# A change to a kernel

A Trainium2 kernel in Tile. Each change is traced through the code before it is run; then its result is given, and at the end why.

## The inputs

From the reference program:

~~~python
D_MODEL = 1024
BATCH = 1
SEQ = 128
DEPTH = 2
DEC_BATCH = 1
DEC_SEQ = 512
PAST_LEN = 128
GRID_W = 64
N_AB = (DEPTH + 1) // 2
N_C = DEPTH // 2
MLA_HEADS = 8
QK_NOPE_DIM = 64
QK_ROPE_DIM = 32
V_HEAD_DIM = 64
Q_LORA_RANK = 384
KV_LORA_RANK = 256
ROPE_BASE = 10000.0
ROPE_AXIS_DIM = QK_ROPE_DIM // 2
Q_BLOCK = 128
ATTN_SCALE = (QK_NOPE_DIM + QK_ROPE_DIM) ** -0.5
GMLP_GROUPS = 8
GMLP_CHUNK = 128
GMLP_WIDTH = D_MODEL // 2
GMLP_GROUP_DIM = GMLP_WIDTH // GMLP_GROUPS
QA_END = Q_LORA_RANK
KVA_END = QA_END + KV_LORA_RANK
KPE_END = KVA_END + QK_ROPE_DIM
IN_AB = KPE_END + 2 * GMLP_WIDTH
MIX_AB = MLA_HEADS * V_HEAD_DIM + GMLP_WIDTH
POOL_WINDOWS = (2, 4, 8, 16)
POOL_GROUP_DIM = D_MODEL // len(POOL_WINDOWS)
D_FF = 4 * D_MODEL
N_MOD = 6
EPS = 1e-6
kernel_name = 'hybrid_mla_gmlp_pool_diffusion_step'
_first_inputs = setup_inputs
_narrow_inputs = setup_inputs
~~~

The reference program's inputs, by name, type and shape:

~~~text
x_prompt: float32 [1, 128, 1024]
x_sample: float32 [1, 512, 1024]
cache_ckv: float32 [1, 1, 128, 256]
cache_kpe: float32 [1, 1, 128, 32]
c: float32 [1, 1024]
c_ctx: float32 [1024]
w_mod: float32 [2, 1024, 6144]
b_mod: float32 [2, 6144]
norm1_g: float32 [2, 1024]
norm2_g: float32 [2, 1024]
w_in_ab: float32 [1, 1024, 1696]
q_a_g: float32 [1, 384]
kv_a_g: float32 [1, 256]
w_q_b: float32 [1, 384, 768]
w_kv_b: float32 [1, 256, 1024]
gmlp_v_g: float32 [1, 512]
w_spatial: float32 [1, 8, 128, 128]
b_spatial: float32 [1, 8, 128]
w_out_ab: float32 [1, 1024, 1024]
w_pool: float32 [1, 4, 256, 256]
pool_scale: float32 [1, 1024]
w_ff1: float32 [2, 1024, 4096]
w_ff2: float32 [2, 4096, 1024]
final_g: float32 [1024]
~~~

## The kernel

This version passes the check below. Parts that the changes do not touch are left out, as marked.

~~~python
from contextlib import ExitStack
import numpy as np
import concourse.bass as bass
import concourse.tile as tile
from concourse import mybir
from concourse._compat import with_exitstack
from concourse.masks import make_identity
F32 = mybir.dt.float32
F32R = mybir.dt.float32r
AF = mybir.ActivationFunctionType
ALU = mybir.AluOpType
AX = mybir.AxisListType
PSUM = bass.MemoryType.PSUM
DRAM = bass.MemoryType.DRAM
D = 1024
KD = D // 128
NS, NP = 512, 128
T = NS + NP
NT = T // 128
NH = 8
NOPE, ROPE, VD = 64, 32, 64
# ... lines 22 to 28 left out
EPS = 1e-6
SCALE = float((NOPE + ROPE) ** -0.5)
PAD = 8
HW = 340
RAWB = 5
POOL_AT = 5
# ... lines 35 to 40 stand in the diff
def segs(c):
    out = []
    if c[0] < NS:
        out.append((c[0], min(c[1], NS), 0))
    if c[1] > NS:
        out.append((max(c[0], NS), c[1], 1))
# ... lines 47 to 50 left out
class Background:
    def __init__(self):
        self.q = []
    def add(self, g):
        self.q.append(g)
    def step(self, n=1):
        while n > 0 and self.q:
# ... lines 58 to 61 left out
            except StopIteration:
                self.q.pop(0)
# ... lines 64 to 66 left out
class Weights:
    def __init__(self, nc, raw):
        self.nc, self.raw = nc, raw
        self.items, self.loaded, self.done = [], 0, 0
        self.raw_live, self.raw_cap, self.tiles, self.live, self.cap = 0, RAWB, {}, 0, 0
        self.raws = {}
        self.slots = None
        self.caps = {}
# ... lines 75 to 80 stand in the diff
    def loads(self):
        while self.loaded < len(self.items):
            key, loads, size, use = self.items[self.loaded]
            self.raw_cap = self.caps.get(key, self.raw_cap)
            if self.raw_live + len(loads) > self.raw_cap:
                return
            ts = []
            for src, shape in loads:
                t = self.raw.tile([128, 1024], F32, tag="raw", name="raw")
# ... lines 90 to 93 left out
                self.nc.sync.dma_start(out=v, in_=src)
                ts.append(t)
# ... lines 96 to 98 left out
    def pump(self, n=1):
        if self.skip:
            self.skip = False
            return
        while n > 0 and self.done < len(self.items):
            key, loads, size, use = self.items[self.done]
            own = self.own.get(key)
            if use is None and own is None and self.live >= self.cap or key == self.hold:
                return
            self.loads()
            if self.done not in self.raws:
                return
            ts = self.raws.pop(self.done)
            if use is None:
                if own is None:
                    w = self.slots.tile([128, 2, 1024], F32R, tag="w", name="w")
                    self.live += 1
                else:
# ... lines 117 to 123 stand in the diff
                rest = None
            else:
                rest = use(ts)
            self.done += 1
            for f in self.later:
                f[0] -= 1
            self.flush(0)
            if rest:
                self.skip = False
                d = self.done
                self.pump()
                rest()
                self.skip = self.done > d
            self.used(len(loads))
            n -= 1
# ... lines 139 to 146 left out
    def need(self, key):
        while key not in self.tiles:
            self.skip = False
            d = self.done
            self.pump(1)
            assert self.done > d, (key, self.items[self.done][0], self.live)
        return self.tiles[key]
    def free(self, key):
        del self.tiles[key]
        self.live -= key not in self.own
@with_exitstack
def body(ctx, tc, a):
    nc = tc.nc
    mm = nc.tensor.matmul
    act = nc.scalar.activation
    vec = nc.vector
    enter = ctx.enter_context
    enter(tc.manual_schedule())
    def pool(name, bufs, side=None, space=None):
        kw = {"reuse_waits": "tile"}
        if side:
            kw["side"] = side
        if space is not None:
            kw["space"] = space
        s = ExitStack()
        p = s.enter_context(tc.tile_pool(name=name, bufs=bufs, **kw))
        return p, s
    const, s_const = pool("const", 1)
    hp, s_hp = pool("hp", 16)
    xp, s_xp = pool("xp", 2)
    rawp, s_raw = pool("rawp", RAWB)
    sc, s_sc = pool("sc", 5)
    dr, s_dr = pool("dr", 1, space=DRAM)
    psa, s_psa = pool("psa", 1, space=PSUM)
    st = Weights(nc, rawp)
    bg = Background()
    def hl(hi, lo, src):
        act(out=hi, in_=src, func=AF.Copy)
        vec.tensor_tensor(out=lo, in0=src, in1=hi.bitcast(F32), op=ALU.subtract)
    NV = a["vecs"].shape[1]
    vecs = const.tile([128, NV], F32, name="vecs")
    cvec = const.tile([128, KD, 2], F32, name="cvec")
    nc.scalar.dma_start(out=cvec, in_=a["cvec"])
    nc.scalar.dma_start(out=vecs, in_=a["vecs"])
    ident = const.tile([128, 128], F32, name="ident")
    make_identity(nc, ident)
    ones = const.tile([128, 1], F32, name="ones")
    nc.gpsimd.memset(ones, 1.0)
    eps = const.tile([128, 1], F32, name="eps")
    nc.gpsimd.memset(eps, EPS)
# ... lines 197 to 205 left out
    sl = const.tile([128, KD, 2], F32, name="sl")
    act(out=sl, in_=cvec, func=AF.Exp, scale=-1.0)
    vec.tensor_scalar(out=sl, in0=sl, scalar1=1.0, scalar2=None, op0=ALU.add)
    vec.reciprocal(sl, sl)
    cs = const.tile([128, KD, 32], F32, name="cs")
    nc.gpsimd.memset(cs, 0.0)
    vec.tensor_tensor(out=cs[:, :, 0:2], in0=cvec, in1=sl, op=ALU.mult)
    modc = {}
    mod_ps = {}
    def mod_use(l, g, k):
        def use(ts):
            if k == 0:
                mod_ps[l, g] = psa.tile([128, 512], F32, tag="mod", name="mod_ps")
            ps = mod_ps[l, g]
            for j in range(4):
                mm(
# ... lines 222 to 226 left out
                    tile_position=(0, 32 * j),
# ... lines 228 to 231 left out
    def mod_end(l, g):
        ps = mod_ps.pop((l, g))
        row = sc.tile([128, 512], F32, tag="modrow", name="modrow", bufs=1)
        vec.tensor_copy(row, ps)
        pt = psa.tile([128, 4, 4, 32], F32, tag="mod", name="mod_pt")
        for i in range(4):
            nc.tensor.transpose(
                pt[:, i, :, :].rearrange("p j c -> p (j c)"), row[:, i * 128:(i + 1) * 128], ident
            )
        m = const.tile([128, 4, 4, 2], F32, name=f"mod{l}{g}")
        b = V["b_mod", l][:, 16 * g:16 * g + 16].rearrange("p (j i) -> p j i", j=4)
        for c in range(2):
            vec.tensor_tensor(
                out=m[:, :, :, c], in0=pt[:, :, :, c].rearrange("p i j -> p j i"), in1=b, op=ALU.add
# ... lines 246 to 249 left out
    def mod_done(l, j, m):
        modc[l, j] = m
        if j == 1 or j == 4:
            gain = V["n1" if j == 1 else "n2", l]
            s = const.tile([128, 8, 2], F32, name=f"s{l}{j}")
# ... lines 255 to 259 left out
        if l == 1 and j == 2:
            gp = const.tile([128, 8, 2], F32, name="gp")
            vec.tensor_tensor(
                out=gp, in0=m, in1=V["pool_scale"].unsqueeze(2).to_broadcast([128, 8, 2]), op=ALU.mult
            )
            vec.tensor_scalar(out=gp[:, 0:2], in0=gp[:, 0:2], scalar1=0.5, scalar2=None, op0=ALU.mult)
            modc[l, j, "p"] = gp
    sel = const.tile([128, 2], F32, name="sel")
# ... lines 268 to 273 stand in the diff
    rows0 = {}
    def mod0_rows(ts, f):
        half = slice(256 * (f % 2), 256 * (f % 2) + 256)
        ps = mod0_ps[:, half]
        for h in range(2):
            for j in range(4):
                mm(
# ... lines 281 to 285 left out
                    tile_position=(0, 32 * j),
                )
        rows0[f] = mod0_row[:, half]
        vec.tensor_copy(rows0[f], ps)
    def mod0_cols(f, p):
        row = rows0.pop(f)
        for i in range(2):
            mm(p[:, 2 * i:2 * i + 2], lhsT=row[:, tok(i)], rhs=sel, start=True, stop=True)
# ... lines 294 to 300 left out
    def add_mod(l, g, ks=range(KD)):
        for k in ks:
            w = a["w_mod"][l, k * 128:(k + 1) * 128, :]
            st.add(
                ("mod", l, g, k),
# ... lines 306 to 311 left out
    def vmod_use(l, j, k):
        def use(ts):
            if k == 0:
                mod_ps[l, j] = [rawp.tile([128, 1024], F32, tag="raw", name=f"acc{c}") for c in range(2)]
            acc, raw = mod_ps[l, j], ts[0]
            w = [cs[:, k, c:c + 1] for c in range(2)]
            if k == 0:
                vec.tensor_scalar(out=acc[0], in0=raw, scalar1=w[0], scalar2=None, op0=ALU.mult)
            else:
                vec.scalar_tensor_tensor(out=acc[0], in0=raw, scalar=w[0], in1=acc[0], op0=ALU.mult, op1=ALU.add)
            if k == KD - 1:
                st.later += [[VM_LAG[0], lambda: vmod_sum(l, j)], [VM_LAG[1], lambda: vmod_end(l, j)]]
            def rest():
                act(out=raw if k else acc[1], in_=raw, func=AF.Copy, scale=w[1])
                if k:
                    nc.gpsimd.tensor_tensor(out=acc[1], in0=acc[1], in1=raw, op=ALU.add)
            return rest
        return use
    def vmod_sum(l, j):
        acc = mod_ps.pop((l, j))
        ps = psa.tile([128, 512], F32, tag="mod", name="mod_ps")
        for q in range(4):
            mm(
                ps[32 * q:32 * q + 32, :], lhsT=one, rhs=acc[q % 2][:, 512 * (q // 2):512 * (q // 2) + 512],
                start=True, stop=True, tile_position=(0, 32 * q),
            )
        row = sc.tile([128, 512], F32, tag="modrow", name="modrow", bufs=1)
        vec.tensor_copy(row, ps)
        mod_ps[l, j] = row
    def vmod_end(l, j):
        row = mod_ps.pop((l, j))
        pt = psa.tile([128, 4, 4, 32], F32, tag="mod", name="vmod_pt")
        for i in range(4):
            nc.tensor.transpose(pt[:, i, :, :].rearrange("p q n -> p (q n)"), row[:, tok(i)], ident)
        m = const.tile([128, 8, 2], F32, name=f"mod{l}{j}")
        for h in range(2):
            b = V["b_mod", l][:, 8 * j + 4 * h:8 * j + 4 * h + 4]
            vec.tensor_tensor(
                out=m[:, 4 * h:4 * h + 4, :], in0=pt[:, :, 2 * h:2 * h + 2, 0],
# ... lines 351 to 353 left out
    def vmods(l):
        for j in range(6):
            for k in range(KD):
                w = a["w_mod"][l, k * 128:(k + 1) * 128, j * 1024:(j + 1) * 1024]
                yield ("mod", l, j, k), [(w, (1024,))], 0, vmod_use(l, j, k)
            yield None
    def tok(t):
        return slice(t * 128, (t + 1) * 128)
    def rows(w, k0, nk, c0, n):
        return w[k0 * 128:(k0 + nk) * 128, c0:c0 + n].rearrange("(k p) n -> p k n", p=128)
# ... lines 364 to 373 left out
    for nm, c0 in (("v", 1184), ("u", 672)):
        for k in range(0, KD, 2):
            st.add((nm, k), [(rows(w_in, k, 2, c0, GW), (2, GW))], 1024)
    for k in range(3):
        st.add(("wq", k), [(a["w_qx"][k * 128:(k + 1) * 128, :], (1024,))], 1024)
    st.add(("ws",), [(a["w_sp"], (1024,))], 1024)
    for k in range(2):
        st.add(("wkv", k), [(a["w_kvx"][k * 128:(k + 1) * 128, :], (1024,))], 1024)
    add_mod(0, 1)
    add_mod(0, 2)
    st.hold = ("mod", 0, 1, 0)
# ... lines 385 to 399 left out
    for l in range(2):
        add_w1(l, 0)
        vm = vmods(1)
        for b in range(1, NFB + 1):
            n0 = len(st.items)
# ... lines 405 to 407 left out
            if l == 0:
                ws, st.items[n0:] = st.items[n0:], []
                for i, w in enumerate(ws):
                    st.items.append(w)
                    v = next(vm, None) if VM_AT[0] <= 8 * b + i < VM_AT[1] else None
                    if v:
                        st.items.append(v)
                        st.caps.setdefault(v[0], RAWB - 2)
    def new_x():
        hs = [xp.tile([128, 4, T], F32, tag="X", name=f"x{i}") for i in range(2)]
        return [hs[k // 4][:, k % 4, :] for k in range(KD)], hs
    x, xh = new_x()
# ... lines 420 to 426 stand in the diff
    junk = tq.rearrange("p a t -> p (a t)")[:, 0:1024]
    xr = right.tile([128, KD, T], F32, tag="vn", name="xr")
    xts = xr.rearrange("p k t -> p (k t)").rearrange("p (t n) -> p t n", t=NT)
    for t in range(NT):
        xt = xts[:, t, :]
        nc.sync.dma_start(out=xt, in_=a["x"][tok(t), :])
        act(out=junk, in_=xt, func=AF.Square, accum_out=ssx[:, t:t + 1])
        for q in range(2):
            pt = psp.tile([128, 4, 128], F32, tag="z", name="xt_ps")
            for i in range(4):
                nc.tensor.transpose(pt[:, i, :], xt[:, tok(4 * q + i)], ident)
            vec.tensor_copy(xh[q][:, :, tok(t)], pt)
    st.loads()
    def rsqrt_cols(ss, n, dim, nm, scale=1.0):
        y, t, v = (sc.tile([128, 8], F32, tag="m", name=nm + i, bufs=10)[:, 0:n] for i in "ytv")
        vec.tensor_scalar(out=v, in0=ss, scalar1=1.0 / dim, scalar2=EPS, op0=ALU.mult, op1=ALU.add)
        act(out=y, in_=v, func=AF.Sqrt)
        vec.reciprocal(y, y)
        vec.tensor_tensor(out=t, in0=y, in1=v, op=ALU.mult)
        vec.scalar_tensor_tensor(out=t, in0=t, scalar=-0.5, in1=y, op0=ALU.mult, op1=ALU.mult)
        vec.scalar_tensor_tensor(out=y, in0=t, scalar=1.5, in1=y, op0=ALU.add, op1=ALU.mult)
        if scale != 1.0:
            vec.tensor_scalar(out=y, in0=y, scalar1=scale, scalar2=None, op0=ALU.mult)
        return y
    def subtiles(c):
        n = c[1] - c[0]
        out = [(o, 0) for o in range(0, n - 127, 128)]
        if n % 128:
            out.append((n - 128, 128 - n % 128))
        return out
    def spread(R, y, c):
        for j, (o, skip) in enumerate(subtiles(c)):
            mm(
# ... lines 460 to 462 left out
    class Norm:
        n_made = 0
        def __init__(self, x, c, eng=None):
# ... lines 466 to 469 left out
            self.seen, self.last = 0, []
            self.nm = f"nrm{Norm.n_made}"
            self.psum = lambda: psa.tile([128, 512], F32, tag="a", name="R_ps")
        def new(self, nm):
            return sc.tile([128, 332], F32, tag="n", name=nm)[:, 0:self.n]
        def square(self, k):
            if self.pairs is None:
                q = self.new("sq")
            else:
                if self.seen % 2 == 0:
                    self.pairs.append(new_hc("sq").bitcast(F32))
# ... lines 481 to 486 left out
            elif self.seen < KD - 1:
                self.wait.append(q)
                if self.eng is nc.gpsimd:
                    self.add()
            else:
                self.last.append(q)
# ... lines 493 to 496 left out
        def rest(self):
# ... lines 498 to 501 left out
            for j, (o, _) in enumerate(sub):
                for i, q in enumerate([self.acc] + self.last):
                    mm(cols[:, j:j + 1], lhsT=q[:, o:o + 128], rhs=ones, start=(i == 0), stop=(i == 2))
# ... lines 505 to 513 left out
    def norm_h(N, s, sh, H):
# ... lines 515 to 517 left out
        for k in range(KD + 1):
            if k < KD:
                t = N.new("ht")
                ts.append(t)
                H.append(new_hc(f"h{k}"))
                for c0, c1, m in segs(c):
                    v = slice(c0 - c[0], c1 - c[0])
                    vec.scalar_tensor_tensor(
                        out=t[:, v], in0=x[k][:, c0:c1], scalar=s[:, k, m:m + 1], in1=N.R[:, v],
# ... lines 527 to 529 left out
            if k:
                for c0, c1, m in segs(c):
                    v = slice(c0 - c[0], c1 - c[0])
                    vec.scalar_tensor_tensor(
                        out=H[k - 1][:, 1, v], in0=ts[k - 1][:, v], scalar=sh[:, k - 1, m:m + 1],
                        in1=H[k - 1][:, 0, v].bitcast(F32), op0=ALU.add, op1=ALU.subtract,
# ... lines 536 to 541 stand in the diff
    C0 = ((0, 332), (332, T))
    vec.tensor_reduce(
        out=sel, in_=ident.rearrange("p (j q) -> p q j", j=4)[:, 0:2, :], op=ALU.add, axis=AX.X
    )
    vec.tensor_scalar(out=b1, in0=V["b_mod", 0][:, 8:16], scalar1=1.0, scalar2=None, op0=ALU.add)
    rx = rsqrt_cols(ssx, NT, D, "rx")
    Rx = psa.tile([128, 512], F32, tag="a", name="Rx_ps")
    spread(Rx, rx, (0, NS))
    misc = psp.tile([128, 512], F32, tag="z", name="misc_ps")
    spread(misc[:, 0:NP], rx[:, 4:], (NS, T))
    H = [(new_h(f"hh{k}"), new_h(f"hl{k}")) for k in range(KD)]
    s, sh = modc[0, 1, "s"], modc[0, 0]
    def first_h(k):
        for c0, c1, m, R in ((0, NS, 0, Rx), (NS, T, 1, misc[:, 0:NP])):
            hi, lo = (t[:, c0:c1] for t in H[k])
            xv, b = xr[:, k, c0:c1], sh[:, k, m:m + 1]
            vec.scalar_tensor_tensor(
                out=xv, in0=x[k][:, c0:c1], scalar=s[:, k, m:m + 1], in1=R, op0=ALU.mult, op1=ALU.mult
            )
            act(out=hi, in_=xv, func=AF.Identity, bias=b)
# ... lines 562 to 564 left out
    def low(k, m):
        c0, c1 = (0, NS) if m == 0 else (NS, T)
        vec.scalar_tensor_tensor(
            out=H[k][1][:, c0:c1], in0=xr[:, k, c0:c1], scalar=sh[:, k, m:m + 1],
            in1=H[k][0][:, c0:c1].bitcast(F32), op0=ALU.add, op1=ALU.subtract,
        )
    def mm3(ps, st_, mv, first, last):
        mm(ps, lhsT=st_[0], rhs=mv[0], start=first, stop=False)
        mm(ps, lhsT=st_[0], rhs=mv[1], start=False, stop=False)
        mm(ps, lhsT=st_[1], rhs=mv[0], start=False, stop=last)
    def z_block(nm, items, n, pre=None):
        ps = [psp.tile([128, 512], F32, tag="z", name=f"{nm}_ps") for _ in range(NT)]
        for k0, nk in items:
            w = st.need((nm, k0))
            for k in range(k0, k0 + nk):
# ... lines 580 to 582 left out
                for t in range(NT):
                    mm3(
                        ps[t][:, 0:n],
                        (H[k][0][:, tok(t)], H[k][1][:, tok(t)]),
# ... lines 587 to 593 left out
            if k0 != items[-1][0]:
                st.pump(2)
        return ps
    gkv = right.tile([128, RKV], F32, name="gkv")
    kcs = right.tile([128, 2, NS // 128, ROPE], F32, name="kcs")
    kpe = right.tile([128, 6, ROPE], F32, name="kpe")
    ps_kv = [psp.tile([128, 512], F32, tag="z", name="kv_ps") for _ in range(NT)]
    def kv_step(k):
# ... lines 602 to 605 left out
        for t in range(NT):
            mm3(
                ps_kv[t][:, 0:n],
                (H[k][0][:, tok(t)], H[k][1][:, tok(t)]),
# ... lines 610 to 615 left out
    st.pump(2)
    for f in range(KD + KV_LAG):
        if f < KD:
            if f < KD - 1:
                while f + 1 not in rows0:
                    st.pump()
# ... lines 622 to 651 left out
        vec.tensor_tensor(out=rot[:, 0], in0=kpe[:, 1:5, :], in1=kcs[:, 0], op=ALU.mult)
# ... lines 653 to 657 left out
        vec.tensor_tensor(out=kpe[:, 1:5, :], in0=rot[:, 0], in1=rot[:, 1], op=ALU.add)
# ... lines 659 to 674 left out
    def ckv_post():
        for j in range(6):
# ... lines 677 to 679 left out
            hi = ckvT[0][:, :, tok(j)]
# ... lines 681 to 687 left out
    for k0 in range(0, KD, 2):
        w = st.need(("qa", k0))
        for k in (k0, k0 + 1):
            o = (k - k0) * RQ
            for m in range(3):
                for c in C0:
# ... lines 694 to 703 left out
        if k0 < KD - 2:
            st.pump(2)
    bg.drain()
    ug = [xp.tile([128, NT, GW], F32, tag="X", name=f"ug{i}") for i in range(2)]
    ssq = ug[0].rearrange("p t n -> p (t n)")[:, 0:T]
    qs = ug[1].rearrange("p t n -> p (t n)")[:, 0:3 * T].rearrange("p (m n) -> p m n", m=3)
    for m in range(3):
        for c in C0:
            dst, p = qs[:, m, c[0]:c[1]], ps_qa[m, c][:, 0:c[1] - c[0]]
            if c is C0[0]:
                act(out=dst, in_=p, func=AF.Copy)
            else:
                vec.tensor_copy(dst, p)
    def qa_post():
        for m in range(3):
            g = V["q_a_g"][:, m:m + 1]
            act(out=qaT[0][:, m, :], in_=qs[:, m, :], func=AF.Copy, scale=g)
# ... lines 721 to 725 left out
            vec.scalar_tensor_tensor(
                out=qaT[1][:, m, :], in0=qs[:, m, :], scalar=g, in1=qaT[0][:, m, :].bitcast(F32),
                op0=ALU.mult, op1=ALU.subtract,
# ... lines 729 to 731 left out
        p = psa.tile([128, 512], F32, tag="a", name="ssq_ps")
        for t in range(NT):
            mm(p[:, t:t + 1], lhsT=ssq[:, tok(t)], rhs=ones, start=True, stop=True)
        rq = rsqrt_cols(p[:, 0:NT], NT, RQ, "rq", SCALE)
        yield "stop"
        for c, j0 in (((0, NS), 0), ((NS, T), 4)):
            R = psa.tile([128, 512], F32, tag="a", name="Rq_ps")[:, 0:c[1] - c[0]]
# ... lines 739 to 747 left out
    ssv = const.tile([128, NT], F32, name="ssv")
    vn = right.tile([128, 2, NT, GW], F32R, tag="vn", name="vn")
    for t in range(NT):
        act(out=ug[1][:, t, :], in_=ps_v[t], func=AF.Gelu_apprx_tanh)
    def v_post():
        for t in range(NT):
            junk = sc.tile([128, 512], F32, tag="modrow", name="junk5", bufs=1)
# ... lines 755 to 760 left out
            vec.scalar_tensor_tensor(out=v, in0=v, scalar=rv_[:, t:t + 1], in1=gv, op0=ALU.mult, op1=ALU.mult)
            hl(vn[:, 0, t, :], vn[:, 1, t, :], v)
            yield
    bg.add(v_post())
    ps_u = z_block("u", [(k, 2) for k in range(0, KD, 2)], GW)
    for t in range(NT):
# ... lines 767 to 777 stand in the diff
        for c in C0:
            n = c[1] - c[0]
            p = psp.tile([128, 512], F32, tag="z", name="q_ps")[:, 0:n]
            for k in range(3):
                w = st.need(("wq", k))
                mm3(
                    p,
                    (w[:, 0, tok(h)], w[:, 1, tok(h)]),
                    (qaT[0][:, k, c[0]:c[1]], qaT[1][:, k, c[0]:c[1]]),
                    k == 0,
                    k == 2,
                )
# ... lines 790 to 796 stand in the diff
    for k in range(3):
        st.free(("wq", k))
    bg.drain()
    ws = st.need(("ws",))
    for g in range(8):
        p = psp.tile([128, NT, 64], F32, tag="z", name="gm_ps")
        mm3(
            p,
            (ws[:, 0, tok(g)], ws[:, 1, tok(g)]),
# ... lines 806 to 809 left out
        u = ug[0][:, :, g * 64:(g + 1) * 64]
        vec.scalar_tensor_tensor(out=u, in0=p, scalar=V["b_s"][:, g:g + 1], in1=u, op0=ALU.add, op1=ALU.mult)
    st.free(("ws",))
    wkv = [st.need(("wkv", k)) for k in range(2)]
    s_wk.close()
# ... lines 815 to 821 stand in the diff
            out=ev[64:128, :, 0, :], in_=ckvT[i][64:128, 2, :].unsqueeze(1).to_broadcast([64, NH // 2, NKEY])
        )
        nc.gpsimd.dma_start(
            out=ev[0:64, :, 1, :], in_=ckvT[i][0:64, 2, :].unsqueeze(1).to_broadcast([64, NH // 2, NKEY])
        )
    for hp_ in range(NH // 2):
        for c0 in (0, 384):
            p = psp.tile([128, 512], F32, tag="z", name="kT_ps")[:, 0:384]
            for k in range(2):
                mm3(
                    p,
                    (wkv[k][:, 0, tok(hp_)], wkv[k][:, 1, tok(hp_)]),
                    (ckvT[0][:, k, c0:c0 + 384], ckvT[1][:, k, c0:c0 + 384]),
# ... lines 835 to 847 stand in the diff
            mm3(
                p,
                (ckvT[0][:, k, tok(j)], ckvT[1][:, k, tok(j)]),
                (wkv[k][:, 0, 512:1024], wkv[k][:, 1, 512:1024]),
                k == 0,
# ... lines 853 to 876 stand in the diff
            return
        ps = ps_s.tile([128, 2, 512], F32, tag="s", name="s_ps")
        if kind == "s":
            for x0 in range(2):
                mm3(
                    ps[:, x0, 0:320],
                    (Q[h][0][:, tok(t)], Q[h][1][:, tok(t)]),
                    (kT[0][:, h, x0 * 320:(x0 + 1) * 320], kT[1][:, h, x0 * 320:(x0 + 1) * 320]),
                    True,
                    True,
                )
        else:
            for e in range(2):
                mm3(
                    ps[:, 0, e * 128:(e + 1) * 128],
                    (Q[2 * h + e][0][:, NS:T], Q[2 * h + e][1][:, NS:T]),
                    (kT[0][:, 2 * h + e, PAST + NS:NKEY], kT[1][:, 2 * h + e, PAST + NS:NKEY]),
                    True,
                    True,
                )
        cell[i] = ps
    def maxima(i):
        kind, h, t = steps[i]
        if kind == "g":
            return
        ps = cell[i]
        m = sc.tile([128, 8], F32, tag="m", name="m", bufs=10)
        if kind == "s":
            v = ps[:, :, 0:320]
            vec.tensor_reduce(out=m[:, 0:1], in_=v, op=ALU.max, axis=AX.XY, negate=True)
        else:
            v = ps[:, 0, 0:256].rearrange("p (e n) -> p e n", e=2)
            vec.tensor_reduce(out=m[:, 0:2], in_=v, op=ALU.max, axis=AX.X, negate=True)
        cell[i] = (v, m)
    def exps(i):
        kind, h, t = steps[i]
# ... lines 913 to 919 stand in the diff
                accum_out=m[:, 2:3],
            )
        else:
            for e in range(2):
                act(
                    out=P[:, e * 128:(e + 1) * 128], in_=v[:, e, :], func=AF.Exp, bias=m[:, e:e + 1],
                    accum_out=m[:, 2 + e:3 + e],
                )
        cell[i] = (P, m)
    def scale(i):
        kind, h, t = steps[i]
        if kind == "g":
            return
        P, m = cell[i]
        n = 1 if kind == "s" else 2
        w = 640 if kind == "s" else 128
        vec.reciprocal(m[:, 4:4 + n], m[:, 2:2 + n])
        for e in range(n):
            Pe = P[:, e * w:(e + 1) * w]
            nc.gpsimd.tensor_scalar(
                out=Pe, in0=Pe, scalar1=m[:, 4 + e:5 + e], scalar2=1.0, op0=ALU.mult, op1=ALU.mult
            )
    def out_tiles(p_):
# ... lines 943 to 972 stand in the diff
            late = []
            for src, c0, c1 in ((pt, 0, 384), (p2, 384, T)):
                for ci, c in enumerate(C0):
                    a0, a1 = max(c0, c[0]), min(c1, c[1])
                    if a0 < a1:
                        hi, lo = (G[h][ci][:, i_, a0 - c[0]:a1 - c[0]] for i_ in range(2))
                        late.append((hi, lo, src[:, a0 - c0:a1 - c0]))
# ... lines 980 to 1080 stand in the diff
    def residual(ps, d, c, gate, col=None):
        for c0, c1, m in segs(c):
            xv = x[d][:, c0:c1]
            p0 = col(c0) if col else c0 - c[0]
            vec.scalar_tensor_tensor(
                out=xv, in0=ps[:, p0:p0 + c1 - c0], scalar=gate[:, d, m:m + 1], in1=xv, op0=ALU.mult, op1=ALU.add
# ... lines 1087 to 1090 left out
    H = [[], []]
    for ci, c in enumerate(C0):
        n = c[1] - c[0]
        N = Norm(x, c)
        for d0, nd in ((0, 6), (6, 2)) if ci == 0 else ((d, 1) for d in range(KD)):
            pss = [bank("wo_ps", n) for _ in range(nd)]
            for j, k in enumerate(wo_k):
                w = st.need(("wo", k))
                for d in range(d0, d0 + nd):
                    mm3(
                        pss[d - d0],
                        (w[:, 0, tok(d)], w[:, 1, tok(d)]),
# ... lines 1103 to 1113 left out
            if ci and d0 >= 3:
                st.pump()
        bg.add(norm_h(N, modc[0, 4, "s"], modc[0, 3], H[ci]))
        bg.step()
    def mlp(l, C, H, lead, CL, per_d, per_c, mid, tick=None):
        A = {}
        def up(b, f, ci, tick=None):
            n = C[ci][1] - C[ci][0]
            ps = bank("up_ps", n)
            for k in range(KD):
                if k == 4 and tick:
                    tick()
                key = ("w1", l, b, k)
                o = f * 128
                if key not in W1:
                    key, o = ("w1", l, b, k - 1), o + 512
                w = st.need(key)
# ... lines 1131 to 1138 left out
        def square_relu(b, f, pss):
            if (b, f) not in A:
                A[b, f] = fa.tile([128, 2, T], F32R, tag="aa", name="aa")
            aa = A[b, f]
            r = fr.tile([128, 2, 352], F32, tag="r", name="r").rearrange("p a n -> p (a n)")
# ... lines 1144 to 1148 left out
            lo, hi = C[pss[0][0]][0], C[pss[-1][0]][1]
            act(out=aa[:, 0, lo:hi], in_=r[:, lo:hi], func=AF.Copy)
            vec.tensor_tensor(
                out=aa[:, 1, lo:hi], in0=r[:, lo:hi], in1=aa[:, 0, lo:hi].bitcast(F32), op=ALU.subtract
            )
        def down(b, d, c, ps=None, last=True):
            first = ps is None
            if first:
# ... lines 1157 to 1173 left out
        for ci in range(2):
# ... lines 1175 to 1243 left out
    def pool_h(ci):
# ... lines 1245 to 1247 left out
        for g in G_ORDER:
            for k in (2 * g, 2 * g + 1):
                t = N.new("pt")
                vec.tensor_tensor(out=t, in0=x[k][:, c[0]:c[1]], in1=N.R, op=ALU.mult)
                for c0, c1, m in segs(c):
                    v = slice(c0 - c[0], c1 - c[0])
                    p0 = pcol(ci, c0)
                    act(
                        out=hg[ci, g][:, k % 2, p0:p0 + c1 - c0], in_=t[:, v], func=AF.Identity,
                        scale=s[:, k, m:m + 1], bias=sh[:, k, m:m + 1],
# ... lines 1258 to 1274 left out
                own = [rawp.tile([128, 1024], F32, tag="raw", name=f"win{j}") for j in range(2)]
# ... lines 1276 to 1288 left out
    def pool_diff(ci, g):
        c = C1[ci]
        W = 2 << g
        src = cell.pop(("win", g)) if g else None
# ... lines 1293 to 1306 left out
        vec.scalar_tensor_tensor(out=dif, in0=src, scalar=1.0 / W, in1=hv, op0=ALU.mult, op1=ALU.subtract)
        for e, n, at_ in ((0, 1, 0), (1, 2, NS - PAD), (3, 1, T - PAD)):
            if c[0] <= at_ < c[1]:
                v0 = pcol(ci, at_) - p0
                d_, s_, h_ = (
# ... lines 1312 to 1330 left out
        y = rawp.tile([128, D], F32, tag="raw", name="y")
        ss = sc.tile([128, 8], F32, tag="m", name="ssy", bufs=10)
        ps = []
# ... lines 1334 to 1340 left out
        vec.tensor_tensor(out=ss[:, 2:3], in0=ss[:, 0:1], in1=ss[:, 1:2], op=ALU.add)
# ... lines 1342 to 1350 left out
            fg = rawp.tile([128, D], F32, tag="raw", name="fg")
# ... lines 1352 to 1357 left out
    def pool_mm(ci, N):
# ... lines 1359 to 1361 left out
        for g in G_ORDER[1:] + G_ORDER[:1]:
            for m in range(2):
                ps = bank("pool_ps", L)
                for k in range(2):
                    mm(
                        ps, lhsT=wp[g][:, k, tok(m)], rhs=PDs[ci, g][:, k, :],
                        start=(k == 0), stop=(k == 1),
                    )
                residual(ps, 2 * g + m, c, modc[1, 2, "p"], lambda c0: pcol(ci, c0) - p0)
# ... lines 1371 to 1373 left out
    def load_wp():
        src = a["w_pool"].rearrange("g (k p) n -> p g k n", p=128)
        for g in G_ORDER[1:] + G_ORDER[:1]:
            wp[g] = new_hc(f"wp{g}").bitcast(F32).rearrange("p a n -> p (a n)")[:, 0:512]
            wp[g] = wp[g].rearrange("p (k n) -> p k n", k=2)
            nc.sync.dma_start(out=wp[g], in_=src[:, g])
    def tick0(c):
        if c == C0[1]:
            bg.step(3)
    def per_d0(c, d):
        if d == 0:
            norms[c] = Norm(x, c)
            if c == C0[1]:
                norms[c].pairs = []
        norms[c].square(d)
        if c == C0[1]:
# ... lines 1390 to 1394 left out
    def per_c0(c):
        if c == C0[0]:
# ... lines 1397 to 1401 left out
    mlp(0, C0, H, FB, C0, per_d0, per_c0, None, tick0)
    H = [[], []]
    N[1] = Norm(x, C1[1], vec)
    norms[C0[1]].psum = lambda: bank("R_ps", 512)
# ... lines 1406 to 1410 left out
    st.raw_cap = RAWB
    st.caps["w1", 1, 1, 2] = RAWB - 2
    go(g0, 2)
    next_h()
    st.pump(2)
# ... lines 1416 to 1418 left out
    st.pump(2)
    go(g0)
    go(g1)
    st.lo = nc.gpsimd
    for _ in range(4):
        go(g0)
        st.pump()
    st.lo = vec
    run_gen(g0)
    bg.add(g1)
    def mid1(i):
        if i == 3:
            bg.drain()
            st.raw_cap = RAWB
            st.loads()
        if i == MID_AT:
# ... lines 1435 to 1441 stand in the diff
def _tables():
    f = np.float32
    t = np.arange(NS)
    inv = (f(10000.0) ** (-np.arange(0, 16, 2, dtype=f) / f(16))).astype(f)
    ang = np.stack([(t // 64).astype(f)[:, None] * inv, (t % 64).astype(f)[:, None] * inv], axis=1)
    cos, sin = np.cos(ang).astype(f), np.sin(ang).astype(f)
    c = np.stack([cos, cos], axis=2).reshape(NS, ROPE)
    s = np.stack([-sin, sin], axis=2).reshape(NS, ROPE)
    kcs = np.stack([c, s]).reshape(2, NS // 128, 128, ROPE).transpose(2, 0, 1, 3)
    tq = np.ones((128, 2, T), f)
    for par, (pe, sw) in enumerate(((64, 96), (0, 32))):
        tq[pe:pe + 32, par, 0:NS] = c.T
        tq[sw:sw + 32, par, 0:NS] = s.T
        tq[sw:sw + 32, par, NS:T] = 0.0
    cnt = np.zeros((4, 4, 8), f)
    for g, w in enumerate((2, 4, 8, 16)):
        for e, n in ((0, NS), (2, NP)):
# ... lines 1459 to 1464 left out
def kernel(**inputs):
    import concourse.bacc as _bacc
    from concourse.bass_utils import run_bass_kernel_spmd as _run
    i = {k: np.asarray(v) for k, v in inputs.items()}
    kcs, tq, cnt = _tables()
    w_q = i["w_q_b"][0].reshape(RQ, NH, NOPE + ROPE)
    nope, pe = w_q[..., :NOPE], w_q[..., NOPE:]
    sw = pe.reshape(RQ, NH, 2, 2, 8)[:, :, :, ::-1].reshape(RQ, NH, ROPE)
    even = np.concatenate([nope, pe, sw], axis=-1)
    odd = np.concatenate([pe, sw, nope], axis=-1)
    w_qx = np.stack([even[:, 0::2], odd[:, 1::2]], axis=2).reshape(RQ, NH * 128)
    w_kv = i["w_kv_b"][0].reshape(RKV, NH, 2, 64).transpose(0, 2, 1, 3).reshape(RKV, 1024)
# ... lines 1477 to 1503 left out
    outs = {"y": (T, D), "new_ckv": (NP, RKV), "new_kpe": (NP, ROPE)}
    nc = _bacc.Bacc("TRN2", target_bir_lowering=False, num_devices=1)
    a = {}
    for n in arrays:
        arrays[n] = np.ascontiguousarray(arrays[n])
        a[n] = nc.dram_tensor(n, arrays[n].shape, mybir.dt.from_np(arrays[n].dtype), kind="ExternalInput").ap()
    for n, shape in outs.items():
        a[n] = nc.dram_tensor(n, shape, F32, kind="ExternalOutput").ap()
# ... lines 1512 to 1515 left out
    return (
        y[NS:].reshape(1, NP, D),
        y[:NS].reshape(1, NS, D),
        r["new_ckv"].reshape(1, 1, NP, RKV),
        r["new_kpe"].reshape(1, 1, NP, ROPE),
    )
~~~

## The check

Each version is built for the chip and then run in the instruction-level simulator with its race detector on. The run must end, and the outputs must be finite and agree with the reference within bounds. A version can fail by a data race, a semaphore race, a deadlock, NaN or inf, wrong values, a read of memory that it has not written, or a refusal by the build. The simulator fills memory that was never written with NaN and refuses most reads of bytes that still belong to an earlier tile. Tile gives a tile its slot at its first write; tiles of one tag take their slots in the order in which the code first writes them, while other ready work may be reordered; a deadlock over slots is found when the kernel is built.

## Change 1, to the kernel above

~~~diff
--- before.py
+++ after.py
@@ -35,6 +35,8 @@
 MID_AT = 5
 VM_LAG = 3, 4
 AHEAD = 4
+SPLIT = 3
+SLOW = "ws", "wkv"
 VM_AT = 11, 64
 KV_LAG = 1
 KV_AT = {0: 0, 2: 3, 5: 6}
@@ -75,6 +77,7 @@
         self.lo = nc.vector
         self.own = {}
         self.hold = None
+        self.slow = ()
         self.later, self.skip = [], False
     def add(self, key, loads, size, use=None):
         self.items.append((key, loads, size, use))
@@ -117,7 +120,8 @@
                     w = own()
                 r = ts[0][:, 0:size]
                 self.nc.scalar.activation(out=w[:, 0, 0:size], in_=r, func=AF.Copy)
-                self.lo.tensor_tensor(
+                lo = self.nc.gpsimd if key[0] in self.slow else self.lo
+                lo.tensor_tensor(
                     out=w[:, 1, 0:size], in0=r, in1=w[:, 0, 0:size].bitcast(F32), op=ALU.subtract
                 )
                 self.tiles[key] = w
@@ -268,6 +272,7 @@
     b1 = const.tile([128, KD], F32, name="b1")
     mod0_ps = psa.tile([128, 512], F32, tag="mod", name="mod0_ps")
     mod0_row = sc.tile([128, 512], F32, tag="modrow", name="mod0_row", bufs=1)
+    dummy = const.tile([128, 1], F32, name="dummy")
     sh0 = const.tile([128, KD, 2], F32, name="sh0")
     s0 = const.tile([128, KD, 2], F32, name="s0")
     modc[0, 0], modc[0, 1, "s"] = sh0, s0
@@ -420,7 +425,7 @@
     psp, s_ps = pool("ps0", 6, space=PSUM)
     right0, s_r0 = pool("right0", 1, side="right")
     right, s_r1 = pool("right1", 1, side="right")
-    act(out=mod0_row[:, 0:1], in_=eps, func=AF.Sqrt)
+    act(out=dummy, in_=eps, func=AF.Sqrt)
     ssx = const.tile([128, NT], F32, name="ssx")
     wkv_t = [right0.tile([128, 2, 1024], F32R, name=f"wkv{k}") for k in range(2)]
     tq = right.tile([128, 2, T], F32, name="tq")
@@ -536,6 +541,7 @@
                     )
                 yield
     wk, s_wk = pool("wk0", 4, side="right")
+    st.slow = SLOW
     st.slots, st.cap = wk, 4
     for k in range(2):
         st.own["wkv", k] = lambda k=k: wkv_t[k]
@@ -767,11 +773,9 @@
         act(out=ug[0][:, t, :], in_=ps_u[t], func=AF.Gelu_apprx_tanh)
     Q, last = [], []
     def late(*now):
-        if last:
-            lo, t, hi = last.pop()
+        for lo, t, hi in last:
             vec.tensor_tensor(out=lo, in0=t, in1=hi.bitcast(F32), op=ALU.subtract)
-        if now:
-            last.append(now)
+        last[:] = now
     for h in range(NH):
         q = (new_h(f"qh{h}"), new_h(f"ql{h}"))
         Q.append(q)
@@ -790,7 +794,7 @@
             t = sc.tile([128, 332], F32, tag="n", name="qt")[:, 0:n]
             vec.tensor_tensor(out=t, in0=p, in1=tq[:, h % 2, c[0]:c[1]], op=ALU.mult)
             act(out=q[0][:, c[0]:c[1]], in_=t, func=AF.Copy)
-            late(q[1][:, c[0]:c[1]], t, q[0][:, c[0]:c[1]])
+            late((q[1][:, c[0]:c[1]], t, q[0][:, c[0]:c[1]]))
         if h % 2:
             st.pump()
     late()
@@ -815,7 +819,7 @@
     s_r1.close()
     kvp, s_kv = pool("kvp", 1)
     kT = [kvp.tile([128, NH, NKEY], F32R, name=f"kT{i}") for i in range(2)]
-    vv = kvp.tile([128, 6, NH, 2, VD], F32R, name="vv")
+    vv = kvp.tile([128, 6, NH, VD], F32, name="vv")
     for i in range(2):
         ev = kT[i].rearrange("p (a b) n -> p a b n", b=2)
         nc.gpsimd.dma_start(
@@ -835,13 +839,13 @@
                     k == 0,
                     k == 1,
                 )
+            now = []
             for e in range(2):
                 r = slice(64 * e, 64 * e + 64)
-                hi = kT[0][r, 2 * hp_ + e, c0:c0 + 384]
+                hi, lo = (t[r, 2 * hp_ + e, c0:c0 + 384] for t in kT)
                 act(out=hi, in_=p[r, :], func=AF.Copy)
-                vec.tensor_tensor(
-                    out=kT[1][r, 2 * hp_ + e, c0:c0 + 384], in0=p[r, :], in1=hi.bitcast(F32), op=ALU.subtract
-                )
+                now.append((lo, p[r, :], hi))
+            late(*now)
     for j in range(6):
         p = psp.tile([128, 512], F32, tag="z", name="v_ps")
         for k in range(2):
@@ -853,24 +857,22 @@
                 k == 1,
             )
         p = p.rearrange("p (h d) -> p h d", h=NH)
-        act(out=vv[:, j, :, 0, :], in_=p, func=AF.Copy)
-        vec.tensor_tensor(
-            out=vv[:, j, :, 1, :], in0=p, in1=vv[:, j, :, 0, :].bitcast(F32), op=ALU.subtract
-        )
+        (vec.tensor_copy if j % 2 else nc.scalar.copy)(vv[:, j], p)
+        if j == 0:
+            act(out=dummy, in_=eps, func=AF.Exp)
+            late()
     s_r0.close()
     s_ps.close()
     at, s_at = pool("at", 1, side="right")
     ps_s, s_pss = pool("ps_s", 2, space=PSUM)
     ps_t, s_pst = pool("ps_t", 2, space=PSUM)
-    PTl = at.tile([128, 4, 5, 128], F32R, name="PTl")
-    PTh = [at.tile([128, 4, 5, 128], F32R, name="PTh0"), xp.tile([128, 4, 5, 128], F32R, tag="X", name="PTh1")]
-    PTp = [at.tile([128, 2, 128], F32R, name=f"PTp{i}") for i in range(2)]
+    PT = [at.tile([128, 4, 5, 128], F32, name="PT0"), xp.tile([128, 4, 5, 128], F32, tag="X", name="PT1")]
+    PTp = rawp.tile([128, 2, 128], F32, tag="raw", name="PTp")
     O, G = {}, {}
     cell = {}
     steps = []
     for p_ in range(NH // 2):
-        steps += [("s", 2 * p_, t) for t in range(4)] + [("s", 2 * p_ + 1, t) for t in range(2)]
-        steps += [("p", p_, 0)] + [("s", 2 * p_ + 1, t) for t in range(2, 4)] + [("g", p_, 0)]
+        steps += [("s", 2 * p_ + e, t) for e in range(2) for t in range(4)] + [("p", p_, 0), ("g", p_, 0)]
     def scores(i):
         kind, h, t = steps[i]
         if kind == "g":
@@ -913,7 +915,7 @@
         if kind == "g":
             return
         v, m = cell[i]
-        P = at.tile([128, 5 * 128], F32, tag="P", name="P", bufs=5)
+        P = at.tile([128, 5 * 128], F32, tag="P", name="P", bufs=4)
         if kind == "s":
             act(
                 out=P.rearrange("p (a b) -> p a b", a=2), in_=v, func=AF.Exp, bias=m[:, 0:1],
@@ -943,30 +945,38 @@
         if p_ not in O:
             O[p_] = [new_hc(f"o{p_}{ci}") for ci in range(2)]
         return O[p_]
+    n_t = [0]
+    def t_bank():
+        if st.items[st.done][0] != st.hold:
+            return ps_t.tile([128, 512], F32, tag="t", name="t_ps")
+        n_t[0] += 1
+        if n_t[0] % 3:
+            return ps_t.tile([128, 512], F32, tag="t", name="t_ps")
+        return psa.tile([128, 512], F32, tag="mod", name="t_ps")
     def transposes(i):
         kind, h, t = steps[i]
         todo = []
         if kind == "s":
             P = cell.pop(i)[0]
-            parts = [t_.rearrange("p t j n -> p (t j n)") for t_ in (PTh[h % 2], PTl)]
+            part = PT[h % 2].rearrange("p t j n -> p (t j n)")
             for j in range(5):
                 b = 5 * t + j
                 if b % 4 == 0:
-                    cell["pt"] = ps_t.tile([128, 512], F32, tag="t", name="t_ps")
+                    cell["pt"] = t_bank()
                 nc.tensor.transpose(cell["pt"][:, tok(b % 4)], P[:, tok(j)], ident)
                 if b % 4 == 3:
                     v = slice((b - 3) * 128, (b + 1) * 128)
-                    todo.append((parts[0][:, v], parts[1][:, v], cell["pt"]))
+                    todo.append((part[:, v], cell["pt"]))
             return todo
-        pt = ps_t.tile([128, 512], F32, tag="t", name="t_ps")
+        pt = t_bank()
         if kind == "p":
             P = cell.pop(i)[0]
             for e in range(2):
                 nc.tensor.transpose(pt[:, tok(e)], P[:, tok(e)], ident)
-            todo.append((PTp[0], PTp[1], pt[:, 0:256].rearrange("p (j n) -> p j n", j=2)))
+            todo.append((PTp, pt[:, 0:256].rearrange("p (j n) -> p j n", j=2)))
         else:
             G[h] = [new_hc(f"g{h}{ci}") for ci in range(2)]
-            p2 = ps_t.tile([128, 512], F32, tag="t", name="t_ps")
+            p2 = t_bank()
             for j in range(NT):
                 dst = pt[:, tok(j)] if j < 3 else p2[:, tok(j - 3)]
                 nc.tensor.transpose(dst, ug[0][:, j, h * 128:(h + 1) * 128], ident)
@@ -980,101 +990,90 @@
             cell["late"] = late
         return todo
     events = {}
-    def merge(i, parts):
-        made, hls = [], []
-        def copies():
-            for ps, c0, n, dst, r in parts:
-                t = at.tile([128, 512], F32, tag="ot", name="ot", bufs=3)
-                act(out=t[0:64, 0:n], in_=ps[64:128, :], func=AF.Copy)
-                made.append(t)
-        def sums():
-            for (ps, c0, n, dst, r), t in zip(parts, made):
-                vec.tensor_tensor(out=t[r, 0:n], in0=ps[0:64, :], in1=t[0:64, 0:n], op=ALU.add)
-        def highs():
-            for (ps, c0, n, dst, r), t in zip(parts, made):
-                for ci, c in enumerate(C0):
-                    a0, a1 = max(c0, c[0]), min(c0 + n, c[1])
-                    if a0 < a1:
-                        v = t[r, a0 - c0:a1 - c0]
-                        hi, lo = (dst[ci][r, j, a0 - c[0]:a1 - c[0]] for j in range(2))
-                        act(out=hi, in_=v, func=AF.Copy)
-                        hls.append((v, hi, lo))
-        def lows():
-            for v, hi, lo in hls:
-                nc.gpsimd.tensor_tensor(out=lo, in0=v, in1=hi.bitcast(F32), op=ALU.subtract)
-        for j, f in enumerate((copies, sums, highs, lows)):
-            events.setdefault(i + j, []).append(f)
+    def pair(ps, n, j, p_, first, last):
+        for e in range(2):
+            rhs = PT[e][:, :, j, :] if n == NS else PTp[:, e, :]
+            mm(
+                ps[64 * e:64 * e + 64, 0:n], lhsT=vv[:, j, 2 * p_ + e, :], rhs=rhs,
+                start=first, stop=last, tile_position=(0, 64 * e),
+            )
+    def heads_out(p_, ps, t0, n):
+        o = out_tiles(p_)
+        los = []
+        for ci, c in enumerate(C0):
+            a0, a1 = max(t0, c[0]), min(t0 + n, c[1])
+            if a0 < a1:
+                src = ps[:, a0 - t0:a1 - t0]
+                hi, lo = (o[ci][:, j, a0 - c[0]:a1 - c[0]] for j in range(2))
+                act(out=hi, in_=src, func=AF.Copy)
+                los.append((hi, lo, src))
+        return lows_of(los)
     def values(i, now):
         kind, h, t = steps[i]
-        if kind == "s" and t == 3:
+        if kind == "s" and h % 2 and t == 3:
             ps = psa.tile([128, 512], F32, tag="a", name="o_ps")
-            for n in range(10):
-                mm(
-                    ps, lhsT=vv[:, n % 5, h].rearrange("p a d -> p (a d)"),
-                    rhs=(PTh[h % 2], PTl)[n // 5][:, :, n % 5, :], start=(n == 0), stop=(n == 9),
-                )
-            o = out_tiles(h // 2)
-            r = slice(64 * (h % 2), 64 * (h % 2) + 64)
-            merge(now, [(ps, 0, NS, o, r)])
+            cell["o"] = ps
+            for j in range(SPLIT):
+                pair(ps, NS, j, h // 2, j == 0, False)
         elif kind == "p":
-            ps = psa.tile([128, 512], F32, tag="a", name="op_ps")
-            o = out_tiles(h)
-            for e in range(2):
-                for n in range(2):
-                    mm(
-                        ps[:, tok(e)], lhsT=vv[:, 5, 2 * h + e].rearrange("p a d -> p (a d)"), rhs=PTp[n][:, e, :],
-                        start=(n == 0), stop=(n == 1),
-                    )
-            merge(now, [(ps[:, tok(e)], NS, NP, o, slice(64 * e, 64 * e + 64)) for e in range(2)])
+            ps = cell.pop("o")
+            for j in range(SPLIT, 5):
+                pair(ps, NS, j, h, False, j == 4)
+            events.setdefault(now, []).append(lambda: heads_out(h, ps, 0, NS))
+        elif kind == "g":
+            ps = psa.tile([128, 512], F32, tag="mod" if h == NH // 2 - 1 else "a", name="op_ps")
+            pair(ps, NP, 5, h, True, True)
+            events.setdefault(now, []).append(lambda: heads_out(h, ps, NS, NP))
     def lows_of(todo):
         def f():
             for hi, lo, src in todo:
                 vec.tensor_tensor(out=lo, in0=src, in1=hi.bitcast(F32), op=ALU.subtract)
         return f
     n_st = len(steps)
+    st.raw_cap = RAWB - 1
     st.hold = "wo", 0
-    LAG, held = 3, None
-    for i in range(n_st + LAG + 5):
+    LAG, turn = 3, [0]
+    def copy(out, src):
+        turn[0] += 1
+        (vec.tensor_copy if turn[0] % 2 else nc.scalar.copy)(out, src)
+    for i in range(n_st + LAG + 2):
         todo = []
         if i < n_st:
             scores(i)
+        if i % 3 != 2:
+            st.pump()
         if 0 <= i - LAG < n_st:
             todo = transposes(i - LAG)
-        st.pump()
         if 0 <= i - LAG - 1 < n_st:
             values(i - LAG - 1, i)
+        if i < n_st:
+            maxima(i)
         if 0 <= i - 1 < n_st:
             scale(i - 1)
-        if i < n_st:
-            maxima(i)
-        if held:
-            held()
-            held = None
-        for hi, lo, src in todo:
-            act(out=hi, in_=src, func=AF.Copy)
-        if i < n_st:
-            exps(i)
-        if LAG <= i < n_st + LAG and steps[i - LAG][0] == "s" and steps[i - LAG][2] == 0:
-            held = lows_of(todo)
-        else:
-            lows_of(todo)()
         for hi, lo, src in cell.pop("late", ()):
             act(out=hi, in_=src, func=AF.Copy)
             vec.tensor_tensor(out=lo, in0=src, in1=hi.bitcast(F32), op=ALU.subtract)
-        for f in events.pop(i, ()):
-            f()
-    assert not events
+        for f in events.pop(i, ()) if i < n_st + LAG else ():
+            f()()
+        for n, (out, src) in enumerate(todo):
+            copy(out, src)
+        if i < n_st:
+            exps(i)
     s_pst.close()
     s_pss.close()
     s_at.close()
     s_kv.close()
+    fr, s_fr = pool("fr", 3, side="right")
+    fa, s_fa = pool("fa", 8, side="right")
     fw, s_fw = pool("fw", 8, side="right")
-    fa, s_fa = pool("fa", 8, side="right")
-    fr, s_fr = pool("fr", 3, side="right")
     psm, s_psm = pool("psm", 6, space=PSUM)
-    st.slots, st.cap, st.hold = fw, 8, None
+    st.slots, st.cap, st.hold, st.raw_cap = fw, 8, None, RAWB
     for k in range(4):
         st.own["w1", 0, 0, k] = lambda: fa.tile([128, 2, 512], F32R, tag="aa", name="w1h")
+    for i in sorted(events):
+        st.pump(2)
+        for f in events[i]:
+            f()()
     x, xh = new_x()
     for i in range(2):
         nc.gpsimd.dma_start(out=xh[i], in_=xs[:, 4 * i:4 * i + 4, :])
@@ -1435,7 +1434,7 @@
             pool_mm(1, N[1])
             bg.add(norm_h(N[1], modc[1, 4, "s"], modc[1, 3], H[1]))
     mlp(1, C1, H, 2 * FB, ((0, 384), (384, T)), lambda c, d: bg.step(2), lambda c: final(c), mid1)
-    for s_ in (s_psm, s_fr, s_fa, s_fw, s_psa, s_dr, s_sc, s_raw, s_xp, s_hp, s_const):
+    for s_ in (s_psm, s_fw, s_fa, s_fr, s_psa, s_dr, s_sc, s_raw, s_xp, s_hp, s_const):
         s_.close()
 def _cols(v):
     return np.ascontiguousarray(v.reshape(-1, 128).T)
~~~

### Trace

1. Hunks, in order.
 - Constants `SPLIT = 3` and `SLOW`. `Weights.slow`; the low half of "ws"/"wkv" weights goes to `nc.gpsimd`.
 - `dummy` [128,1] in `const` takes the Sqrt warm-up in place of `mod0_row[:, 0:1]`.
 - `st.slow = SLOW` is set at the `wk` pool.
 - `late` takes several tuples; the q loop passes one. kT low halves go through `late`, one PSUM tile behind.
 - `vv` becomes [128,6,8,64] F32, copied by DVE or ACT in turn. An Exp goes to `dummy`, then `late()`.
 - `PTl/PTh/PTp` become F32 `PT[0]`, `PT[1]` (tag X) and `PTp` (tag raw). Steps are still ten per pair, in another order.
 - `P` bufs go from 5 to 4. `t_bank` uses tag "t", sometimes psa "mod".
 - `merge` gives way to `pair`, `heads_out` and a split `values`. `raw_cap` is 4 during attention; the main loop is reordered, with leftover events run after the pools change.
 - `fr, fa, fw` open in another order, and the final closes match.

2. `dummy` and `mod0_row`. Does anything rely on the removed column write? The rows are written by `vec.tensor_copy(rows0[f], ps)` over halves of 256, before `mod0_cols` reads `row[:, tok(i)]` of the same half. `dummy` is written by two activations and read by none; `eps` was set by the memset. Growth is one small tile. Closed.

3. `slow`. The GpSimd operands are `r` (raw SBUF), `w[:, 0]` and `w[:, 1]` (SBUF). The Trainium skill's PSUM page bars GpSimd from PSUM; none is involved. `key[0]` is "ws" or "wkv", and the tuple test matches both. `self.slow` exists from the constructor, and the code already uses `st.lo = nc.gpsimd` for the same operation. Closed.

4. `late`. In the q loop `late((lo, t, hi))` gives `now` one tuple, drained on the next call. The final `late()` empties the list before `s_r1.close()`. In the kT loop, trip 1 stores two tuples on p1, trip 2 writes p1's lows and stores p2's. The eighth trip leaves p8's, drained at `j == 0` of the v loop. At most two or three of the six "z" banks are unfinished. Do the partitions match? `lo`, `p[r, :]` and `hi` all start at 64*e. One PSUM input each. All kT lows come before `s_ps.close()` and before scores. Closed.

5. `vv`. `p` is viewed [128,8,64], as is `vv[:, j]`. All six j are written before the first `values`. The new matmul is F32 by F32, so no rounded high/low pair is needed. `lhsT=vv[:, j, 2*p_+e, :]` is 128 by 64; `rhs` is [128,4,128], 512 columns; the output is partitions 64e to 64e+63 at column tile 64e. That agrees with the skill's TensorE rule that the output's start partition sets the column tile. Legal.

6. Accumulation. Do the two groups in one bank clear each other? e=0 covers quadrants 0 and 1, e=1 quadrants 2 and 3. By the PSUM page, `first_mm` clears only the quadrants written. j=0 starts both, j=1,2 continue, j=3,4 follow one step later, and j=4 stops. Nothing else is written in `o_ps` between. Closed.

7. Timetable for pair 0, LAG 3. Steps 0–3 are h=0, 4–7 h=1, 8 "p", 9 "g". PT[0] copies occur at i=3..6, PT[1] at 7..10. `values(7)` at i=11 reads both for j 0..2; `values(8)` at i=12 reads j 3,4. The next PT[0] write is the copy at i=13, after the reads in code, so the write waits on earlier reads. PTp is copied at i=11 and read at i=13; its next write is i=21. Blocks: b=3,7,11,15,19 complete a bank, so all 20 blocks of each PT are written. Closed.

8. psa tag "a", one slot. `o_ps` is first written at i=11, and its last reads are `f()()` at i=12, including lows. `op_ps` is first written at i=13 and read in that iteration's event. The next `o_ps` is at i=21. No cycle. For pair 3: `o_ps` at i=41, read at 42; `op_ps` at i=43 is in "mod". 43 is not below 40+3, so its event waits for the later loop. `events` then holds only key 43, and `psa` is still open.

9. `t_bank`. Can two banks in one step lack slots? At t=0, banks for b 0–3 and b 4 need two; the first is copied in that step. At t=3 the old partial bank and a new one fill and are copied. With every third bank in "mod", no more than two "t" tiles are pending, and two successive ones are never both "mod". Could a modulation tile still own "mod"? The choice needs the next item to be `("wo", 0)`, so all mod items have been used. Whether `mod_end` runs within the last use stands in omitted lines 228 to 231; the only deferral printed is the `st.later` use in `vmod_use`. No failure is shown. At i=43 any "mod" transposes were copied by i=42. The same omission covers that tile.

10. `PTp` in tag raw, five slots. When `raw_cap` becomes 4, up to five raw tiles may be live. Does PTp wait for a tile consumed only after it? Its first write is at i=11. Pumps run at i=0,1,3,4,6,7,9,10, and mod items are no longer held, so several are consumed first; reloads obey 4. At the hold on "wo", four raws plus PTp make five. After the loop the cap is 5; a fifth load waits for PTp's last matmul, already issued at i=43. Closed.

11. `P` bufs 4. `exps(i)` creates P_i; P_(i-1) and P_(i-2) are alive, P_(i-3) was transposed earlier in the same iteration. Three live at most. Scaling of P_(i-1) precedes its transpose at i+2. `maxima(i)` before `scale(i-1)` uses another `m` of ten; no dependence is reversed.

12. `hp`, 16 slots, printed as filled by Q's 16 tiles. At i=12, G[0] and then O[0] need four. Q[0], Q[1] were last read by step 8's scores at i=8, so four are free. The same holds at i=22, 32 and 42. `heads_out` writes O[0][1] columns 332..511 first, then 512..639 at the g event. Both cells are complete. The last comes after the loop, before the "wo" matmuls.

13. Post-loop. `st.pump(2)` runs with slots `fw` already open and hold `None`; "wo" items fill `w` tiles. PSUM: `ps_s` 4 + `ps_t` 2 + `psa` 2 make 8; `psm` 6 + 2 make 8. Close order `s_fw, s_fa, s_fr` reverses the opening. SBUF in attention shrinks: `vv` halves and `PTl` goes. PT[1] is 10240 bytes, equal to an X tile. Closed.

14. Weighing. Nothing printed fails. The riskiest new access is PSUM "mod" shared between `t_bank`, the last `op_ps` and modulation tiles. It is closed by `if st.items[st.done][0] != st.hold:` together with in-iteration copies, leaving only the omitted place of `mod_end`. PTp in the raw pool is the second risk, closed by `st.raw_cap = RAWB - 1` and the pumps before i=11. The forecast is that the version passes.

Verdict before the run: it passes the check (chance of passing: 80 in 100).

### Result

The version passed the check.

## Why change 1 passed

A near version deadlocked:

~~~text
DeadlockException: Deadlock detected!
Tile raw_1091 (needed by I-1092, InstDMACopy from kernel.py::97) is waiting for a slot of tag 'raw' (without tag= or offset=, a tile's tag is its name) of pool 'rawp' (bufs=5); all of that tag's slots are held by raw_1006, raw_809, raw_904, raw_909, raw_967.
Tile junk5_1059 (needed by I-1060, InstActivation from kernel.py::760) is waiting for a slot of tag 'modrow' of pool 'sc' (bufs=1); all of that tag's slots are held by mod0_row_100.
If the tiles on a line above must be live at the same time, raise bufs= for their tag or give some of them another tag.
  line 1513, in kernel: with tile.TileContext(nc) as tc:
~~~

From that version to this one (the hunks that bear on the fault; 13 others are left out):

~~~diff
--- before.py
+++ after.py
@@ -273,4 +273,5 @@
     mod0_ps = psa.tile([128, 512], F32, tag="mod", name="mod0_ps")
     mod0_row = sc.tile([128, 512], F32, tag="modrow", name="mod0_row", bufs=1)
+    dummy = const.tile([128, 1], F32, name="dummy")
     sh0 = const.tile([128, KD, 2], F32, name="sh0")
     s0 = const.tile([128, KD, 2], F32, name="s0")
@@ -857,9 +858,8 @@
             )
         p = p.rearrange("p (h d) -> p h d", h=NH)
-        act(out=vv[:, j, :, 0, :], in_=p, func=AF.Copy)
-        late((vv[:, j, :, 1, :], p, vv[:, j, :, 0, :]))
+        (vec.tensor_copy if j % 2 else nc.scalar.copy)(vv[:, j], p)
         if j == 0:
-            act(out=mod0_row[:, 0:1], in_=eps, func=AF.Exp)
-    late()
+            act(out=dummy, in_=eps, func=AF.Exp)
+            late()
     s_r0.close()
     s_ps.close()
~~~

The change could most easily have broken on the one-slot tag "modrow" (`bufs=1`) in pool `sc`. It warms up the Exp table in the v loop, and that activation needs a destination.

The near version wrote `act(out=mod0_row[:, 0:1], in_=eps, func=AF.Exp)` there. That was a last access to `mod0_row`, so its slot stayed held until then. Earlier in the code `v_post` allocates `junk5` under the same tag, and `bg.drain()` finishes it before the kT and v loops. `junk5` waited for a release that needed the later Exp; the Exp stood behind `junk5`'s activation. The message names it: `junk5_1059` waits for 'modrow', held by `mod0_row_100`. The `raw_1091` line is likely the knock-on: the five raw tiles cannot be released while the stream is stuck.

This version writes to `dummy`, a `const` tile sharing no tag, so `mod0_row` ends with its early rows and columns work. The kernel before the change wrote `mod0_row` outside them only in the early Sqrt, so it was safe.

The rule, a slot frees only after the tile's last access, comes from the message and the code. The near version differs in much else; those other lines were not run alone.

On a chip. No chip run of this version is shown, and a pass in the simulator leaves that open.

The trace in hindsight. The forecast was right. One sentence of step 9 is false as worded. Step 2 came nearest: it covered `dummy` but asked only whether the removed column write was needed, not what a late write would do to the one "modrow" slot. Steps 8 and 10, on psa tag "a" and on `PTp`, recount correctly: `op_ps` of the last pair at i=43, and PTp written at i=11 and read at i=13. Step 9 leans on left-out lines for `mod_end`, and its "all mod items have been used" is too wide: the layer-1 items of `vmods(1)` are appended among the layer-0 `w1` loop's items, which `mlp` uses only after "wo". The argument needs only the layer-0 mod items to be done, and that rests on the left-out place of the "wo" items. Step 12 relies on the left-out `new_h` and `new_hc`. The pass settles these doubts for the simulator only.

To carry over. When a change adds a late scratch write to an existing tile, check whether another tile of the same one-slot tag is first written before it; if so, the late write can hold the slot and deadlock the build.
